# Finer-grained waits in the routing steps and gate projections, and the one-hot gate multiply moved to GpSimd with half-set buffers

A Trainium2 kernel in raw Bass, reviewed for correctness before it was run.

## The reference

~~~python
import jax
import jax.numpy as jnp
from jax import lax
import numpy as np
D_MODEL = 2048
BATCH = 1
SEQ = 512
DEPTH = 1
DEC_BATCH = 8
DEC_SEQ = 8
PAST_LEN = 4096
PAGE_SIZE = 128
CONV_CH = D_MODEL // 2
CONV_WIDTH = 31
GLA_HEADS = 4
GLA_DK = D_MODEL // 2 // GLA_HEADS
GLA_DV = D_MODEL // GLA_HEADS
GLA_KEY = GLA_HEADS * GLA_DK
GLA_VAL = GLA_HEADS * GLA_DV
GATE_RANK = 16
GATE_TEMP = 16.0
GLA_CHUNK = 64
PEER_HEADS = 8
PEER_NKEYS = 128
PEER_EXPERTS = PEER_NKEYS * PEER_NKEYS
PEER_QDIM = 256
PEER_TOPK = 16
PEER_BLOCK = 256
EPS = 1e-6
PROJ_SPLITS = (2 * CONV_CH, GLA_KEY, GLA_KEY, GLA_VAL, GLA_VAL, GATE_RANK, D_MODEL, D_MODEL)
PROJ_COLS = sum(PROJ_SPLITS)
kernel_name = 'conv_gla_gated_peer_step'
def _split_cols(z):
    idx = [int(i) for i in np.cumsum(PROJ_SPLITS)[:-1]]
    return jnp.split(z, idx, axis=-1)
def _rmsnorm(x, g):
    xf = x.astype(jnp.float32)
    y = xf * lax.rsqrt(jnp.mean(xf * xf, axis=-1, keepdims=True) + EPS)
    return (y * g.astype(jnp.float32)).astype(x.dtype)
def _layernorm(x, g, b):
    xf = x.astype(jnp.float32)
    mu = jnp.mean(xf, axis=-1, keepdims=True)
    var = jnp.mean(jnp.square(xf - mu), axis=-1, keepdims=True)
    y = (xf - mu) * lax.rsqrt(var + EPS)
    return (y * g.astype(jnp.float32) + b.astype(jnp.float32)).astype(x.dtype)
def _conv_branch(zc, conv_state, w_dw, b_dw, ln_g, ln_b, w_conv_out):
    a, gate = jnp.split(zc, 2, axis=-1)
    u = a * jax.nn.sigmoid(gate)
    ext = jnp.concatenate([conv_state.astype(u.dtype), u], axis=1)
    c = lax.conv_general_dilated(ext, w_dw[:, None, :].astype(u.dtype), window_strides=(1,), padding='VALID', dimension_numbers=('NWC', 'WIO', 'NWC'), feature_group_count=CONV_CH) + b_dw
    c = jax.nn.silu(_layernorm(c, ln_g, ln_b))
    return c @ w_conv_out, ext[:, ext.shape[1] - (CONV_WIDTH - 1):, :]
def _gla_recurrence(q, k, v, lg, s0):
    bsz, seq = q.shape[0], q.shape[1]
    blk = min(GLA_CHUNK, seq)
    n_blk = -(-seq // blk)
    seq_p = n_blk * blk
    def to_blocks(t):
        t = jnp.pad(t.astype(jnp.float32), ((0, 0), (0, seq_p - seq), (0, 0), (0, 0)))
        return t.reshape(bsz, n_blk, blk, t.shape[2], t.shape[3]).transpose(1, 0, 3, 2, 4)
    causal = jnp.tril(jnp.ones((blk, blk), dtype=bool))[:, :, None]
    def step(s, inp):
        qc, kc, vc, lc = inp
        b = jnp.cumsum(lc, axis=2)
        o_inter = jnp.einsum('bhtd,bhde->bhte', qc * jnp.exp(b), s)
        diff = b[:, :, :, None, :] - b[:, :, None, :, :]
        decay = jnp.exp(jnp.where(causal, diff, -jnp.inf))
        att = jnp.einsum('bhtd,bhsd,bhtsd->bhts', qc, kc, decay)
        o = o_inter + jnp.einsum('bhts,bhse->bhte', att, vc)
        b_last = b[:, :, -1:, :]
        s_new = jnp.exp(b_last[:, :, 0, :])[..., None] * s + jnp.einsum('bhsd,bhse->bhde', kc * jnp.exp(b_last - b), vc)
        return s_new, o
    s_fin, o = lax.scan(step, s0.astype(jnp.float32), (to_blocks(q), to_blocks(k), to_blocks(v), to_blocks(lg)))
    o = o.transpose(1, 0, 3, 2, 4).reshape(bsz, seq_p, GLA_HEADS, GLA_DV)[:, :seq]
    return o, s_fin
def _peer(h, wq, k1, k2, u_tab, v_tab):
    bsz, seq, dm = h.shape
    t = bsz * seq
    hf = h.reshape(t, dm)
    q = (hf @ wq).astype(jnp.float32).reshape(t, PEER_HEADS, 2, PEER_QDIM // 2)
    s1 = jnp.einsum('thd,nd->thn', q[:, :, 0], k1.astype(jnp.float32))
    s2 = jnp.einsum('thd,nd->thn', q[:, :, 1], k2.astype(jnp.float32))
    v1, i1 = lax.top_k(s1, PEER_TOPK)
    v2, i2 = lax.top_k(s2, PEER_TOPK)
    cand = (v1[..., :, None] + v2[..., None, :]).reshape(t, PEER_HEADS, PEER_TOPK * PEER_TOPK)
    cs, ci = lax.top_k(cand, PEER_TOPK)
    e = jnp.take_along_axis(i1, ci // PEER_TOPK, axis=-1) * PEER_NKEYS + jnp.take_along_axis(i2, ci % PEER_TOPK, axis=-1)
    g = jax.nn.softmax(cs, axis=-1)
    e = e.reshape(t, PEER_HEADS * PEER_TOPK)
    g = g.reshape(t, PEER_HEADS * PEER_TOPK).astype(h.dtype)
    blk = min(PEER_BLOCK, t)
    n_blk = -(-t // blk)
    pad = n_blk * blk - t
    hp = jnp.pad(hf, ((0, pad), (0, 0))).reshape(n_blk, blk, dm)
    ep = jnp.pad(e, ((0, pad), (0, 0))).reshape(n_blk, blk, PEER_HEADS * PEER_TOPK)
    gp = jnp.pad(g, ((0, pad), (0, 0))).reshape(n_blk, blk, PEER_HEADS * PEER_TOPK)
    def block(args):
        hb, eb, gb = args
        act = jax.nn.gelu(jnp.einsum('tkd,td->tk', u_tab[eb], hb))
        return jnp.einsum('tk,tkd->td', gb * act, v_tab[eb])
    out = lax.map(block, (hp, ep, gp)).reshape(n_blk * blk, dm)[:t]
    return out.reshape(bsz, seq, dm)
def _layer(x, conv_state, gla_state, norm1_g, w_in, w_a2, b_a, w_dw, b_dw, conv_ln_g, conv_ln_b, w_conv_out, gla_norm_g, w_gla_o, w_mix_out, norm2_g, peer_wq, peer_k1, peer_k2, peer_u, peer_v):
    bsz, seq = x.shape[0], x.shape[1]
    h = _rmsnorm(x, norm1_g)
    zc, zq, zk, zv, zr, za, zga, zgb = _split_cols(h @ w_in)
    a_out, conv_new = _conv_branch(zc, conv_state, w_dw, b_dw, conv_ln_g, conv_ln_b, w_conv_out)
    q = zq.reshape(bsz, seq, GLA_HEADS, GLA_DK) * (GLA_DK ** -0.5)
    k = zk.reshape(bsz, seq, GLA_HEADS, GLA_DK)
    v = zv.reshape(bsz, seq, GLA_HEADS, GLA_DV)
    lg = (jax.nn.log_sigmoid((za @ w_a2 + b_a).astype(jnp.float32)) / GATE_TEMP).reshape(bsz, seq, GLA_HEADS, GLA_DK)
    o, gla_new = _gla_recurrence(q, k, v, lg, gla_state)
    o = o * lax.rsqrt(jnp.mean(o * o, axis=-1, keepdims=True) + EPS)
    o = (o.reshape(bsz, seq, GLA_VAL) * gla_norm_g.astype(jnp.float32)).astype(x.dtype) * jax.nn.silu(zr)
    b_out = o @ w_gla_o
    merged = jax.nn.sigmoid(zga) * a_out + jax.nn.sigmoid(zgb) * b_out
    x = x + merged @ w_mix_out
    x = x + _peer(_rmsnorm(x, norm2_g), peer_wq, peer_k1, peer_k2, peer_u, peer_v)
    return x, conv_new, gla_new
def setup_inputs(seed: int = 0) -> dict:
    key = jax.random.key(seed)
    ks = jax.random.split(key, 23)
    def nrm(k, shape, scale):
        return jax.random.normal(k, shape, jnp.float32) * scale
    return {
        'x_prompt': nrm(ks[0], (BATCH, SEQ, D_MODEL), 1.0),
        'x_sample': nrm(ks[1], (DEC_BATCH, DEC_SEQ, D_MODEL), 1.0),
        'state_conv': nrm(ks[2], (DEPTH, DEC_BATCH, CONV_WIDTH - 1, CONV_CH), 0.5),
        'state_gla': nrm(ks[3], (DEPTH, DEC_BATCH, GLA_HEADS, GLA_DK, GLA_DV), 0.1),
        'norm1_g': 1.0 + nrm(ks[4], (DEPTH, D_MODEL), 0.02),
        'w_in': nrm(ks[5], (DEPTH, D_MODEL, PROJ_COLS), D_MODEL ** -0.5),
        'w_a2': nrm(ks[6], (DEPTH, GATE_RANK, GLA_KEY), GATE_RANK ** -0.5),
        'b_a': nrm(ks[7], (DEPTH, GLA_KEY), 0.01),
        'w_dw': nrm(ks[8], (DEPTH, CONV_WIDTH, CONV_CH), CONV_WIDTH ** -0.5),
        'b_dw': nrm(ks[9], (DEPTH, CONV_CH), 0.01),
        'conv_ln_g': 1.0 + nrm(ks[10], (DEPTH, CONV_CH), 0.02),
        'conv_ln_b': nrm(ks[11], (DEPTH, CONV_CH), 0.01),
        'w_conv_out': nrm(ks[12], (DEPTH, CONV_CH, D_MODEL), CONV_CH ** -0.5),
        'gla_norm_g': 1.0 + nrm(ks[13], (DEPTH, GLA_VAL), 0.02),
        'w_gla_o': nrm(ks[14], (DEPTH, GLA_VAL, D_MODEL), GLA_VAL ** -0.5),
        'w_mix_out': nrm(ks[15], (DEPTH, D_MODEL, D_MODEL), D_MODEL ** -0.5),
        'norm2_g': 1.0 + nrm(ks[16], (DEPTH, D_MODEL), 0.02),
        'peer_wq': nrm(ks[17], (DEPTH, D_MODEL, PEER_HEADS * PEER_QDIM), D_MODEL ** -0.5),
        'peer_k1': nrm(ks[18], (DEPTH, PEER_NKEYS, PEER_QDIM // 2), (PEER_QDIM // 2) ** -0.5),
        'peer_k2': nrm(ks[19], (DEPTH, PEER_NKEYS, PEER_QDIM // 2), (PEER_QDIM // 2) ** -0.5),
        'peer_u': nrm(ks[20], (DEPTH, PEER_EXPERTS, D_MODEL), D_MODEL ** -0.5),
        'peer_v': nrm(ks[21], (DEPTH, PEER_EXPERTS, D_MODEL), 0.5),
        'final_g': 1.0 + nrm(ks[22], (D_MODEL,), 0.02),
    }
def reference(x_prompt, x_sample, state_conv, state_gla, norm1_g, w_in, w_a2, b_a, w_dw, b_dw, conv_ln_g, conv_ln_b, w_conv_out, gla_norm_g, w_gla_o, w_mix_out, norm2_g, peer_wq, peer_k1, peer_k2, peer_u, peer_v, final_g):
    xp = x_prompt
    xs = x_sample
    nb = x_prompt.shape[0]
    conv_p, gla_p, conv_s, gla_s = [], [], [], []
    for l in range(DEPTH):
        params = (norm1_g[l], w_in[l], w_a2[l], b_a[l], w_dw[l], b_dw[l], conv_ln_g[l], conv_ln_b[l], w_conv_out[l], gla_norm_g[l], w_gla_o[l], w_mix_out[l], norm2_g[l], peer_wq[l], peer_k1[l], peer_k2[l], peer_u[l], peer_v[l])
        zero_conv = jnp.zeros((nb, CONV_WIDTH - 1, CONV_CH), x_prompt.dtype)
        zero_gla = jnp.zeros((nb, GLA_HEADS, GLA_DK, GLA_DV), jnp.float32)
        xp, cp, sp = _layer(xp, zero_conv, zero_gla, *params)
        xs, cs, ss = _layer(xs, state_conv[l], state_gla[l], *params)
        conv_p.append(cp.astype(state_conv.dtype))
        gla_p.append(sp.astype(state_gla.dtype))
        conv_s.append(cs.astype(state_conv.dtype))
        gla_s.append(ss.astype(state_gla.dtype))
    y_prompt = _rmsnorm(xp, final_g)
    y_sample = _rmsnorm(xs, final_g)
    return (y_prompt, y_sample, jnp.stack(conv_p), jnp.stack(gla_p), jnp.stack(conv_s), jnp.stack(gla_s))
_drawn_inputs = setup_inputs
def setup_inputs(seed=0):
    import zlib
    import numpy as np
    out = dict(_drawn_inputs(seed))
    spreads = {}
    factors = {'b_a': 5.567, 'b_dw': 2.856, 'conv_ln_b': 3.7, 'gla_norm_g': 2.69, 'final_g': 2.821}
    for name, (base, spread) in spreads.items():
        noise = np.random.default_rng([zlib.crc32(name.encode()), seed]).standard_normal(out[name].shape)
        drawn = base * np.exp(spread * noise) if base else spread * noise
        out[name] = jnp.asarray(drawn.astype(out[name].dtype))
    for name, factor in factors.items():
        out[name] = (out[name] * factor).astype(out[name].dtype)
    return out
~~~

## The kernel before

This version passed the check below.

Parts that the change does not touch are left out, as marked.

~~~python
from contextlib import ExitStack
import numpy as np
import concourse.bass as bass
from concourse import mybir
F32 = mybir.dt.float32
I32 = mybir.dt.int32
U32 = mybir.dt.uint32
ACT = mybir.ActivationFunctionType
ALU = mybir.AluOpType
AX = mybir.AxisListType
P = 128
D = 2048
SEQ, DEC_B, DEC_S = 512, 8, 8
NS = DEC_B * DEC_S
TOK = SEQ + NS
HALF = TOK // 2
KT = D // P
NT = SEQ // P
TT = NT + 1
CONV = 1024
CT = CONV // P
TAPS = 31
HIST = TAPS - 1
HEADS, DK, DV = 4, 256, 512
RANK = 16
PAIR = 256
EPS = 1e-6
PH, NKEY, TOPK, NEXP = 8, 128, 16, 16384
COL_A, COL_G, COL_Q, COL_K, COL_V, COL_R, COL_Z = 0, 1024, 2048, 3072, 4096, 6144, 8192
COL_GA, COL_GB = COL_Z + RANK, COL_Z + RANK + D
LEVELS = [64, 32, 16, 8, 4, 2, 1]
NL = len(LEVELS)
RING = 4
UNITS = 2 * TT
GT = 2
DT = TT - GT
D0 = GT * P
DN = TOK - D0
SLOTS = PH * TOPK
SET, STAGED = 8, 32
SETS = 8
NST = DN // STAGED
NG = NEXP // (2 * P)
STEPS = NG // PH
PER = 2 * GT * TOPK // STEPS
ROWS = PER * STEPS
QUADS = 8
NEG = -3.0e38
USE_X = 0
USE_HIST = 5
USE_CONV = 6
USE_TAIL = 14
USE_ZA1, USE_MEAN1, USE_VAR0 = 15, 16, 16
USE_HEAD, PER_HEAD = 17, 14
USE_GATE = USE_HEAD + HEADS * PER_HEAD
USE_MIX = USE_GATE + 32
USE_H2 = USE_MIX + 8
USE_RT = USE_H2 + TT
USE_WQ = USE_RT + DT
USE_SEL = USE_WQ + PH
USE_G = USE_SEL + 1
USE_V = USE_G + DN // SET // 2
USE_OUT = USE_V + NG * QUADS // 2
N_HEAD, N_GATE, N_MIX, N_WQ = 8, 32, 64, 72
# ... lines 65 to 71 left out
class Chain:
# ... lines 73 to 79 left out
    def __call__(self, ins):
        self.mark(ins)
        self.wait()
    def enter(self, i, per_trip, first=0):
        self.start, self.per = self.base + self.n, per_trip
        self.base, self.n = self.start - first * per_trip + i * per_trip, 0
# ... lines 86 to 88 left out
def trunk(nc, a, o):
    eng_passed.clear()
    ctx = ExitStack()
    with ctx:
        def sb(name, shape, dt=F32):
            return ctx.enter_context(nc.sbuf_tensor(name, shape, dt))
        def sem(name):
            return ctx.enter_context(nc.semaphore(name))
# ... lines 97 to 119 left out
        ARENA = nc.sbuf_bytes_remaining // 4 - 8
# ... lines 121 to 135 left out
        EXT = HIST + SEQ + DEC_B * (HIST + DEC_S)
# ... lines 137 to 144 left out
        merged, convg, gsigB, gsigA, part = layout((KT, TOK), (CT, TOK), (2, TOK), (2, TOK), (2, TOK))
        def part_of(buf, at, *shape):
            n = int(np.prod(shape))
            v = buf[:, at:at + n]
# ... lines 149 to 172 left out
        EACH = 7 * P + 2 * TOPK
        route_at = [4 * P + b * EACH for b in range(2)]
        sc2, cand, oh = ([part_of(work, r + off, *shape) for r in route_at] for off, shape in (
            (0, (2, NKEY)), (2 * P, (TOPK, TOPK)), (2 * P, (2, TOPK, TOPK))))
        cand2 = [part_of(work, r, TOPK * TOPK) for r in route_at]
        v12, i12f, ab, esel = ([part_of(work, r + 6 * P + n * 2 * TOPK, 2, TOPK) for r in route_at] for n in range(4))
        cs = [part_of(work, r + 7 * P, TOPK + 1) for r in route_at]
        gsum = part_of(work, 4 * P + 2 * EACH, PH)
        iota128 = part_of(work, 4 * P + 2 * EACH + PH, P)
        x2 = part_of(work, 0, 2, DN)
        WT = part_of(work, 2 * DN, 2, 2, DN)
        hidden, gelu_t, wexp = (part_of(work, 6 * DN + n * TOPK, TOPK) for n in range(3))
        assert at + 6 * DN + 3 * TOPK <= ARENA and at + 5 * P + 2 * EACH + PH <= ARENA, (at, ARENA)
        ohs = part_of(regB, GT * D, 2, 2, SET, P)
        stage = [part_of(arena, GT * D + st * P * STAGED, P, STAGED) for st in range(2)]
        uraw = wring[:, 0, :, :].rearrange("p k c -> p (k c)").rearrange("p (b d) -> p b d", b=2)
        UT = wring[:, 1, :, :].rearrange("p k c -> p (k c)").rearrange("p (n e) -> p n e", n=2 * KT)
        h2T = normT[:, :, D0:TOK]
        def vblock(pair, b):
            if pair == 0:
                return normT[:, b * KT // 2:(b + 1) * KT // 2, 0:PAIR]
            return regB[:, (GT + b) * D:(GT + b + 1) * D].rearrange("p (k c) -> p k c", c=PAIR)
        ps = ctx.enter_context(nc.psum_tensor("ps", [P, 2, 2, 512], F32))
        pm = ctx.enter_context(nc.psum_tensor("pm", [P, 4, 512], F32))
        gates_dram = nc.dram_tensor("gates", [NST, P, P * STAGED], F32, kind="Internal").ap()
        conv_dram = nc.dram_tensor("conv_spill", [P, CT * TOK], F32, kind="Internal").ap()
        def flat(s):
            return ps[:, s, :, :].rearrange("p b n -> p (b n)")
        def halves(s):
# ... lines 202 to 258 left out
            sem("ss2_done"), sem("ms2_ready"), sem("rms2_ready"), sem("h2_ready"), sem("h2T_ready"))
        qp_ready, keyscores_ready, routed, negmax_ready, softmax_ready, cs_free = (
            sem("qp_ready"), sem("keyscores_ready"), sem("routed"), sem("negmax_ready"), sem("softmax_ready"),
            sem("cs_free"))
        rows_used, gelu_arg, gelu_tanh, hidden_ready = (
            sem("rows_used"), sem("gelu_arg"), sem("gelu_tanh"), sem("hidden_ready"))
        accT_ready, iota_ready, sel_ready, selT_ready, onehot_ready, g_staged, stage_free = (
            sem("accT_ready"), sem("iota_ready"), sem("sel_ready"), sem("selT_ready"), sem("onehot_ready"), sem("g_staged"), sem("stage_free"))
        u_done, tr_done, ut_ready, sq_ready, arg_ready, tanh_ready, x1_ready, wt_ready, back_ready = (
            sem("u_done"), sem("tr_done"), sem("ut_ready"), sem("sq_ready"), sem("arg_ready"), sem("tanh_ready"),
            sem("x1_ready"), sem("wt_ready"), sem("back_ready"))
        idx_ready = sem("idx_ready")
        g_stored, gt_loaded, u_loaded, v_loaded = (
            [sem(f"{name}{k}") for k in range(2)] for name in ("g_stored", "gt_loaded", "u_loaded", "v_loaded"))
        rows_loaded = [sem(f"rows_loaded{k}") for k in range(RING)]
        fg_loaded, peer_done, ss3_done, ms3_ready, rms3_ready, y_ready, y_stored = (
            sem("fg_loaded"), sem("peer_done"), sem("ss3_done"), sem("ms3_ready"),
            sem("rms3_ready"), sem("y_ready"), sem("y_stored"))
        osq_ready, rms_done, gla_ready = sem("osq_ready"), sem("rms_done"), sem("gla_ready")
        block = ctx.enter_context(nc.Block())
        w_in = a["w_in"][0]
        @block.sync
        def _(sp):
            def load(slot, w, rows, col):
                k = rows // P
                sp.dma_start(wring[:, slot, 0:k, :],
                             w[:, bass.ds(col, PAIR)].rearrange("(k p) c -> p k c", p=P)).then_inc(w_loaded[slot], 16)
            for t in range(NT):
                sp.dma_start(x_in[:, t, :], a["x_prompt"][0, t * P:(t + 1) * P, :]).then_inc(x_loaded[t], 16)
            sp.dma_start(x_in[0:NS, NT, :], a["x_sample"].rearrange("b s d -> (b s) d")).then_inc(x_loaded[NT], 16)
            sp.dma_start(g1[:, :], a["norm1_g"].rearrange("o (k p) -> p (o k)", p=P),
                         allow_slow_non_contiguous=True).then_inc(g1_loaded, 16)
            load(0, w_in, D, COL_G)
            load(1, w_in, D, COL_A)
# ... lines 293 to 330 left out
            head_loads(HEADS - 1)
            wait(sp, ps_ready[0], head(HEADS - 1) + 8)
            load(0, w_in, D, COL_GB)
            wait(sp, ps_ready[0], head(HEADS - 1) + 10)
            load(1, a["w_gla_o"][0], D, 0)
            def gate_loads(i):
# ... lines 337 to 367 left out
            def u_load(g, b):
                sp.dma_start(uraw[:, b, :], a["peer_u"][0, bass.ds(g * 2 * P + b * P, P), :]).then_inc(u_loaded[b], 16)
            def gates_load(g, slot):
                sp.dma_start(gT[:, slot, :, :],
# ... lines 372 to 378 left out
            with sp.Fori(0, DN // (SET * SETS)) as r:
                for st in range(2):
                    wait(sp, g_staged, SETS * r + 4 * st + 4)
                    sp.dma_start(gates_dram[bass.ds(2 * r + st, 1), :, :].rearrange("o p c -> p (o c)"),
                                 stage[st].rearrange("p i n -> p (i n)")).then_inc(g_stored[st], 16)
                    wait(sp, g_stored[st], 16 * r + 16)
                    sp.sem_inc(stage_free, 1)
            gates_load(0, 0)
            def dense_loads(i, j, last=False):
                g = STEPS * i + j
                if not last:
# ... lines 390 to 412 left out
        def _(pool):
# ... lines 414 to 435 left out
            pool.dma_start(gln[:, :], a["conv_ln_g"].rearrange("o (k p) -> p (o k)", p=P),
                           allow_slow_non_contiguous=True).then_inc(const_loaded, 16)
            pool.dma_start(bln[:, :], a["conv_ln_b"].rearrange("o (k p) -> p (o k)", p=P),
                           allow_slow_non_contiguous=True).then_inc(const_loaded, 16)
            pool.dma_start(bdw[:, :], a["b_dw"].rearrange("o (k p) -> p (o k)", p=P),
                           allow_slow_non_contiguous=True).then_inc(const_loaded, 16)
            pool.dma_start(ggla[:, :], a["gla_norm_g"].rearrange("o (k p) -> p (o k)", p=P),
                           allow_slow_non_contiguous=True).then_inc(const_loaded, 16)
            for c in range(CT):
                pool.dma_start(wdw[:, c, :], a["w_dw"][0, :, c * P:(c + 1) * P].rearrange("j p -> p j"),
                               allow_slow_non_contiguous=True).then_inc(const_loaded, 16)
            pool.dma_start(wza[:, :, :], w_in[:, COL_Z:COL_Z + RANK].rearrange("(k p) c -> p k c", p=P)
                           ).then_inc(const_loaded, 16)
# ... lines 449 to 494 left out
            with pool.Fori(0, HEADS) as h:
# ... lines 496 to 510 left out
                pool.sem_inc(stores_done, 1)
            wait(pool, gla_ready, 4 * HEADS)
            pool.dma_start(convg[:, :, :].rearrange("p c t -> p (c t)"), conv_dram).then_inc(conv_back, 16)
            wait(pool, ps_ready[0], USE_MIX - 2)
            wait(pool, ps_ready[1], USE_MIX - 2)
            pool.dma_start(resid[:, 0:NT, :], a["x_prompt"][0].rearrange("(t p) d -> p t d", p=P)
                           ).then_inc(resid_loaded, 16)
            pool.dma_start(resid[0:NS, NT, :], a["x_sample"].rearrange("b s d -> (b s) d")).then_inc(resid_loaded, 16)
            wait(pool, merged_ready, D // PAIR + 1)
            pool.dma_start(g2, a["norm2_g"].partition_broadcast(P)).then_inc(g2_loaded, 16)
            for half, key in enumerate(("peer_k1", "peer_k2")):
                pool.dma_start(ktab[:, half, :], a[key][0, :, :]).then_inc(ktab_loaded, 16)
            pool.iota(iota128, pattern=[[1, P]], base=0, channel_multiplier=0,
                      allow_small_or_imprecise_dtypes=True).then_inc(iota_ready, 1)
            def gathers(i):
                for m in range(ROWS):
                    t, k = m // (2 * TOPK), m % (2 * TOPK)
                    if k == 0:
                        wait(pool, rows_used, ROWS * i + m + 1)
                        pool.tensor_copy(idx[:, t, :], idxs[:, t, bass.ds(i * TOPK, TOPK)]).then_inc(idx_ready, 1)
                        wait(pool, idx_ready, GT * i + t + 1)
                    wait(pool, rows_used, ROWS * i + m + 1)
                    pool.indirect_dma_start(
                        ring[:, m % RING, :], None, (a["peer_u"] if k < TOPK else a["peer_v"])[0],
                        bass.IndirectOffsetOnAxis(ap=idx[:, t, k % TOPK:k % TOPK + 1], axis=0),
                        bounds_check=NEXP - 1, oob_is_err=True).then_inc(rows_loaded[m % RING], 16)
            with pool.Fori(0, PH) as i:
                gathers(i)
# ... lines 539 to 542 left out
        def _(pe):
# ... lines 544 to 570 left out
            with pe.Fori(0, CT // 2) as i:
                for half in range(2):
                    pe.wait_ge(w_loaded[half], 16 * i + 16)
                    for j in range(2):
                        project(j, USE_CONV + 2 * i + half, j, half, normT)
# ... lines 576 to 688 left out
                    pe.wait_ge(ps_free[b % 2], u + 11 + b // 2)
                    for j in range(2):
                        last = pe.matmul(ps[:, b % 2, j, :], kdm[0:NS, b % 2, j * P:(j + 1) * P], vt[0:NS, NT, :],
                                         start=True, stop=True)
                    last.then_inc(ps_ready[b % 2], 1)
                pe.wait_ge(osq_ready, h + 1)
                for s in range(2):
                    pe.wait_ge(ps_free[s], u + 15)
                    for e in range(4):
                        last = pe.matmul(ps[:, s, 0, 0:HALF], ones[:, :], sq[:, e, s * HALF:(s + 1) * HALF],
                                         start=(e == 0), stop=(e == 3))
                    last.then_inc(ps_ready[s], 1)
            pe.wait_ge(conv_back, 16)
            pe.wait_ge(gla_ready, 4 * HEADS)
            with pe.Fori(0, D // PAIR) as i:
                for n, (src, kt) in enumerate(((normT, KT), (glaT, KT), (normT, KT), (convg, CT))):
                    pe.wait_ge(w_loaded[n % 2], 32 * i + 16 * (N_GATE // 2 + n // 2 + 1))
                    for j in range(2):
                        project(j, USE_GATE + 4 * i + n, j, n % 2, src, kt)
            pe.wait_ge(merged_ready, D // PAIR + 1)
            with pe.Fori(0, D // PAIR // 2) as i:
                for slot in range(2):
                    pe.wait_ge(w_loaded[slot], 16 * i + 16 * (N_MIX // 2 + 1))
                    project_tok(USE_MIX + 2 * i + slot, slot, merged)
            pe.wait_ge(ktab_loaded, 32)
            for half in range(2):
                last = pe.transpose(pm[:, 3, half * P:(half + 1) * P], ktab[:, half, :], ident[:, :])
            last.then_inc(kkT_ready, 1)
            for t in range(TT):
# ... lines 718 to 728 left out
            with pe.Fori(0, PH // 2) as i:
# ... lines 730 to 734 left out
                for unit in range(UNITS):
                    hh, t = unit // TT, unit % TT
                    wait(pe, routed, UNITS * i + max(unit - 7, 0) + 1)
                    rows = P if t < NT else NS
                    for half in range(2):
# ... lines 740 to 762 left out
            products_u(0)
            pe.wait_ge(sel_ready, DT)
            for s, tiles in ((0, (0, 1)), (1, (2,))):
                pe.wait_ge(ps_free[s], USE_SEL + 1)
                for t in tiles:
                    rows = P if t < NT - GT else NS
                    for kind in range(3):
                        at = (3 * (t % 2) + kind) * P
                        last = pe.transpose(flat(s)[:, at:at + rows], seld[0:rows, t, kind, :], ident[0:rows, 0:rows])
                last.then_inc(ps_ready[s], 1)
            with pe.Fori(0, DN // (SET * SETS)) as r:
                for j in range(SETS):
                    wait(pe, onehot_ready, SETS * r + j + 1)
                    wait(pe, ps_free[j % 2], USE_G + 4 * r + j // 2 + 1)
                    for n in range(SET):
                        last = pe.matmul(flat(j % 2)[:, n * P:(n + 1) * P], ohs[:, j % 2, 1, n, :],
                                         ohs[:, j % 2, 0, n, :], start=True, stop=True)
                    last.then_inc(ps_ready[j % 2], 1)
            def products_v(g, par, q):
                if q == 0:
                    wait(pe, wt_ready, g + 1)
                    wait(pe, v_loaded[par], 16 * (g - par) + 32)
                wait(pe, ps_free[q % 2], USE_V + 4 * g + q // 2 + 1)
                for h in range(2):
                    for b in range(2):
                        last = pe.matmul(ps[:, q % 2, h, 0:DN], vblock(par, b)[:, q, h * P:(h + 1) * P],
                                         WT[:, par, b, :], start=(b == 0), stop=(b == 1))
                last.then_inc(ps_ready[q % 2], 1)
            def dense(i, j, first=False, final=False):
                g = STEPS * i + j
                if not first:
# ... lines 794 to 819 left out
        def _(act):
# ... lines 821 to 852 left out
            def keep_sums(i):
                wait(act, conv_done, 4 * i + 4 + 1)
                for j in range(2):
                    nc.scalar.activation(conv[:, bass.ds(2 * i + j, 1), :], acc[:, j:j + 1, :], ACT.Identity,
                                         bias=bdw[:, bass.ds(2 * i + j, 1)]).then_inc(conv_kept, 1)
            def taps_of(i):
                nc.scalar.activation(wcur[:, :, :], wdw[:, bass.ds(2 * i, 2), :], ACT.Copy).then_inc(wcur_ready, 1)
            taps_of(0)
            gates(0)
# ... lines 862 to 866 left out
            for k, (s, use, n) in enumerate([(0, USE_TAIL, HIST), (1, USE_TAIL, 4 * HIST), (0, USE_TAIL + 1, 4 * HIST)]):
                wait(act, ps_ready[s], use + 1)
                nc.scalar.activation(tails[0:n, k, :], flat(s)[0:n, :], ACT.Copy).then_inc(tail_ready, 1)
                wait(act, tail_ready, k + 1)
                act.sem_inc(ps_free[s], 1)
# ... lines 872 to 895 left out
            with act.Fori(0, HEADS) as h:
# ... lines 897 to 918 left out
                for s in range(2):
                    wait(act, ps_ready[s], u + 4)
                    nc.scalar.activation(bT[:, s, :], flat(s)[:, 0:TOK], ACT.Copy).then_inc(b_ready, 1)
                    wait(act, b_ready, 2 * h + s + 1 + 1)
                    act.sem_inc(ps_free[s], 1)
# ... lines 924 to 948 left out
                def v_keep(p):
                    wait(act, ps_ready[0], u + 5 + p)
                    nc.scalar.activation(vt[:, 0:NT, p * PAIR:(p + 1) * PAIR],
                                         flat(0).rearrange("p (t c) -> p t c", t=NT), ACT.Copy).then_inc(v_ready, 1)
                    wait(act, v_ready, 4 * h + 2 * p + 1)
                    act.sem_inc(ps_free[0], 1)
# ... lines 955 to 983 left out
                wait(act, ps_ready[1], u + 14)
                nc.scalar.activation(sq[:, :, :], glaT[:, bass.ds(4 * h, 4), :], ACT.Square).then_inc(osq_ready, 1)
                for s in range(2):
                    wait(act, ps_ready[s], u + 15)
# ... lines 988 to 992 left out
            step.leave(HEADS)
            wait(act, gla_ready, 4 * HEADS)
            wait(act, stores_done, HEADS + 1)
            with act.Fori(0, D // PAIR) as i:
                for n, (dst, ready, used) in enumerate(((gsigB, gateB_ready, mergedB_ready),
# ... lines 998 to 1131 left out
        def _(dve):
# ... lines 1133 to 1135 left out
            for t in range(TT):
                rows = P if t < NT else NS
                dve.wait_ge(act_step, t + 1)
                dve.tensor_scalar(small[0:rows, TT + t:TT + t + 1], small[0:rows, t:t + 1], 1.0 / D, EPS,
                                  ALU.mult, ALU.add).then_inc(ss_ready, 1)
                dve.wait_ge(rms_ready, t + 1)
                step(dve.reciprocal(small[0:rows, 2 * TT + t:2 * TT + t + 1], small[0:rows, TT + t:TT + t + 1]))
# ... lines 1143 to 1196 left out
            dve.wait_ge(centered, 1)
            dve.tensor_scalar(th(mean_s[:, :]), halves(0), 1.0 / CONV, EPS, ALU.mult, ALU.add).then_inc(sd_ready, 1)
            dve.wait_ge(sd_ready, 2)
            dve.sem_inc(ps_free[0], 1)
# ... lines 1201 to 1206 left out
            dve.scalar_tensor_tensor(out=conv[:, :, :], in0=sq_ln[:, :, :], scalar=1.0, in1=conv[:, :, :],
                                     op0=ALU.add, op1=ALU.mult).then_inc(silu_ready, 1)
            dve.wait_ge(spilled, 16)
            dve.wait_ge(tail_stored, 48)
# ... lines 1211 to 1213 left out
            with dve.Fori(0, HEADS) as h:
# ... lines 1215 to 1261 left out
                def attention(c):
# ... lines 1263 to 1271 left out
                    dve.tensor_reduce(att[0:n, 0:n], masked[0:n, lo:NL + 1, 0:n].rearrange("p l t -> p t l"), AX.X,
                                      ALU.add).then_inc(att_ready, 1)
                    dve.wait_ge(att_ready, TT * h + c + 1 + 1)
                dve.wait_ge(q_ready, 2 * h + 2)
# ... lines 1276 to 1279 left out
                for c in range(NT):
# ... lines 1281 to 1284 left out
                    dve.scalar_tensor_tensor(out=th(rs[:, c, :]), in0=th(rs[:, c, :]), scalar=1.0, in1=halves(0),
                                             op0=ALU.add, op1=ALU.mult).then_inc(rsilu_ready, 1)
                    dve.wait_ge(rsilu_ready, 4 * h + c + 1)
                    dve.sem_inc(ps_free[0], 1)
# ... lines 1289 to 1303 left out
                for b in range(DEC_B):
# ... lines 1305 to 1309 left out
                    for j in range(2):
                        dve.scalar_tensor_tensor(out=sring[:, b % 4, j, :], in0=sring[:, b % 4, j, :],
                                                 scalar=dec[:, j, b:b + 1], in1=ps[:, b % 2, j, :], op0=ALU.mult,
                                                 op1=ALU.add).then_inc(st_updated, 1)
                    dve.wait_ge(st_updated, 2 * DEC_B * h + 2 * b + 2)
                    dve.sem_inc(ps_free[b % 2], 1)
# ... lines 1316 to 1319 left out
                for e in range(4):
                    dve.scalar_tensor_tensor(out=glaT[:, bass.ds(4 * h + e, 1), :].rearrange("p a t -> p (a t)"),
                                             in0=glaT[:, bass.ds(4 * h + e, 1), :].rearrange("p a t -> p (a t)"),
                                             scalar=ggla[:, bass.ds(4 * h + e, 1)], in1=rs[:, e, :],
                                             op0=ALU.mult, op1=ALU.mult).then_inc(gla_ready, 1)
                dve.wait_ge(gla_ready, 4 * h + 4)
            step.leave(HEADS)
            dve.wait_ge(stores_done, HEADS + 1)
            with dve.Fori(0, D // PAIR) as i:
                for n, (gate, ready, done) in enumerate(((gsigB, gateB_ready, mergedB_ready),
# ... lines 1330 to 1332 left out
                    for j in range(2):
# ... lines 1334 to 1337 left out
                        dve.scalar_tensor_tensor(out=dst, in0=th(gate[:, j, :]), scalar=1.0, in1=halves(j),
                                                 op0=ALU.add, op1=ALU.mult).then_inc(done, 1)
                        dve.wait_ge(done, 2 * i + j + 1 + 1)
                        dve.sem_inc(ps_free[j], 1)
                dve.tensor_tensor(merged[:, bass.ds(2 * i, 2), :], merged[:, bass.ds(2 * i, 2), :], part[:, :, :],
                                  ALU.add).then_inc(merged_ready, 1)
            dve.wait_ge(resid_loaded, 32)
            with dve.Fori(0, D // PAIR) as i:
# ... lines 1346 to 1354 left out
            for t in range(TT):
                rows = P if t < NT else NS
                dve.wait_ge(ss2_done, t + 1)
                dve.tensor_scalar(small[0:rows, TT + t:TT + t + 1], small[0:rows, t:t + 1], 1.0 / D, EPS,
                                  ALU.mult, ALU.add).then_inc(ms2_ready, 1)
            dve.wait_ge(rms2_ready, TT)
            for t in range(TT):
                rows = P if t < NT else NS
                step(dve.reciprocal(small[0:rows, 2 * TT + t:2 * TT + t + 1], small[0:rows, TT + t:TT + t + 1]))
                dve.scalar_tensor_tensor(out=h2[0:rows, t, :], in0=resid[0:rows, t, :],
                                         scalar=small[0:rows, 2 * TT + t:2 * TT + t + 1], in1=g2[0:rows, :],
                                         op0=ALU.mult, op1=ALU.mult).then_inc(h2_ready, 1)
            dve.wait_ge(h2_ready, TT)
            dve.wait_ge(kk_ready, 1)
            def route(i, pair):
                units = [(b, 2 * pair + b, P if (2 * pair + b) % TT < NT else NS) for b in range(2)]
                scores = [key_scores(u, n) for _, u, n in units]
                def each(op):
                    for b, u, n in units:
                        step.mark(op(b, n))
                    step.wait()
                def each_half(op):
                    for b, u, n in units:
                        for a_ in range(2):
                            step.mark(op(b, n, a_))
                    step.wait()
                def cands(b, n):
                    return cand[b][0:n, :, :].rearrange("p a b -> p (a b)")
                wait(dve, keyscores_ready, UNITS * i + 2 * pair + 2 + 1)
                each_half(lambda b, n, a_: dve.max(v12[b][0:n, a_, 0:8], scores[b][:, a_, :]))
                each_half(lambda b, n, a_: dve.max_index(i12[0:n, b, a_, 0:8], v12[b][0:n, a_, 0:8],
                                                         scores[b][:, a_, :]))
                each_half(lambda b, n, a_: dve.match_replace(sc2[b][0:n, a_, :], v12[b][0:n, a_, 0:8],
                                                             scores[b][:, a_, :], NEG))
                each_half(lambda b, n, a_: dve.max(v12[b][0:n, a_, 8:16], sc2[b][0:n, a_, :]))
                each_half(lambda b, n, a_: dve.max_index(i12[0:n, b, a_, 8:16], v12[b][0:n, a_, 8:16],
                                                         sc2[b][0:n, a_, :]))
                each(lambda b, n: dve.tensor_tensor(
                    cand[b][0:n, :, :], v12[b][0:n, 0, :].unsqueeze(2).to_broadcast([n, TOPK, TOPK]),
                    v12[b][0:n, 1, :].unsqueeze(1).to_broadcast([n, TOPK, TOPK]), ALU.add))
                wait(dve, softmax_ready, UNITS * i + 2 * pair + 1)
                each(lambda b, n: dve.max(cs[b][0:n, 0:8], cands(b, n)))
                each(lambda b, n: dve.max_index(ci[0:n, b, 0:8], cs[b][0:n, 0:8], cands(b, n)))
                each(lambda b, n: dve.match_replace(cand2[b][0:n, :], cs[b][0:n, 0:8], cands(b, n), NEG))
                each(lambda b, n: dve.max(cs[b][0:n, 8:16], cand2[b][0:n, :]))
                for b, _, n in units:
                    dve.tensor_scalar(cs[b][0:n, TOPK:TOPK + 1], cs[b][0:n, 0:1], -1.0, None, ALU.mult
                                      ).then_inc(negmax_ready, 1)
                each(lambda b, n: dve.max_index(ci[0:n, b, 8:16], cs[b][0:n, 8:16], cand2[b][0:n, :]))
                for b, _, n in units:
                    step.mark(dve.tensor_copy(i12f[b][0:n, :, :], i12[0:n, b, :, :]))
                    step.mark(dve.tensor_scalar(abi[0:n, b, 0, :], ci[0:n, b, :], 4, None, ALU.logical_shift_right))
                    step.mark(dve.tensor_scalar(abi[0:n, b, 1, :], ci[0:n, b, :], TOPK - 1, None, ALU.bitwise_and))
                step.wait()
                each(lambda b, n: dve.tensor_copy(ab[b][0:n, :, :], abi[0:n, b, :, :]))
                each(lambda b, n: dve.tensor_tensor(
                    oh[b][0:n, :, :, :], ab[b][0:n, :, :].unsqueeze(3).to_broadcast([n, 2, TOPK, TOPK]),
                    iota16[0:n, :].unsqueeze(1).unsqueeze(1).to_broadcast([n, 2, TOPK, TOPK]), ALU.is_equal))
                each(lambda b, n: dve.tensor_tensor(
                    oh[b][0:n, :, :, :], oh[b][0:n, :, :, :],
                    i12f[b][0:n, :, :].unsqueeze(2).to_broadcast([n, 2, TOPK, TOPK]), ALU.mult))
                each(lambda b, n: dve.tensor_reduce(esel[b][0:n, :, :], oh[b][0:n, :, :, :], AX.X, ALU.add))
                for b, u, n in units:
                    t = u % TT
                    cols = bass.ds((2 * i + u // TT) * TOPK, TOPK)
                    if t < GT:
                        dve.scalar_tensor_tensor(out=idxs[:, t, cols], in0=esel[b][:, 0, :], scalar=float(NKEY),
                                                 in1=esel[b][:, 1, :], op0=ALU.mult, op1=ALU.add).then_inc(routed, 1)
                    else:
                        dve.tensor_tensor(seld[0:n, t - GT, 0:2, cols], esel[b][0:n, :, :],
                                          ones[0:n, 0:2 * TOPK].rearrange("p (a k) -> p a k", a=2), ALU.mult
                                          ).then_inc(routed, 1)
                wait(dve, routed, UNITS * i + 2 * pair + 2 + 1)
            with dve.Fori(0, PH // 2) as i:
                step.enter(i, (5 * 4 + 6 * 2 + 6 + 4 * 2) * (UNITS // 2))
                for pair in range(UNITS // 2):
# ... lines 1431 to 1436 left out
                step(dve.tensor_reduce(gsum[0:n, :], gates, AX.X, ALU.add))
                step(dve.reciprocal(gsum[0:n, :], gsum[0:n, :]))
                step(dve.tensor_scalar(gsum[0:n, :], gsum[0:n, :], 0.5, None, ALU.mult))
                last = dve.tensor_tensor(gates, gates, gsum[0:n, :].unsqueeze(2).to_broadcast([n, PH, TOPK]), ALU.mult)
                if t < GT:
                    step(last)
                else:
                    last.then_inc(sel_ready, 1)
                    wait(dve, sel_ready, t - GT + 1)
            wait(dve, iota_ready, 1)
            wait(dve, selT_ready, DT)
            with dve.Fori(0, DN // (SET * SETS)) as r:
                for j in range(SETS):
                    n0 = SET * SETS * r + SET * j
                    wait(dve, ps_ready[j % 2], USE_G + 4 * r + j // 2)
                    dve.tensor_tensor(ohs[:, j % 2, 1, :, :], iota128.unsqueeze(1).to_broadcast([P, SET, P]),
                                      selT[:, 1, bass.ds(n0, SET)].unsqueeze(2).to_broadcast([P, SET, P]),
                                      ALU.is_equal)
                    for n in range(SET):
                        last = dve.scalar_tensor_tensor(out=ohs[:, j % 2, 0, n, :], in0=iota128,
                                                        scalar=selT[:, 0, bass.ds(n0 + n, 1)],
                                                        in1=selT[:, 2, bass.ds(n0 + n, 1)].to_broadcast([P, P]),
                                                        op0=ALU.is_equal, op1=ALU.mult)
                    last.then_inc(onehot_ready, 1)
            wait(dve, stage_free, NST + 2)
            dve.sem_inc(rows_used, RING)
            def gathered(i, j, r):
                m = PER * j + r
                t, k = m // (2 * TOPK), m % (2 * TOPK)
                tile = ring[:, m % RING, :]
                if k < TOPK:
                    dve.wait_ge(rows_loaded[m % RING], 16 * (ROWS // RING) * i + 16 * (m // RING) + 16)
                    dve.tensor_tensor_reduce(out=tile, in0=tile, in1=h2[:, t, :], scale=1.0, scalar=0.0,
                                             op0=ALU.mult, op1=ALU.add, accum_out=hidden[:, k:k + 1]
                                             ).then_inc(rows_used, 1)
                else:
                    wait(dve, rows_used, ROWS * i + m + RING)
                    dve.wait_ge(rows_loaded[m % RING], 16 * (ROWS // RING) * i + 16 * (m // RING) + 16)
                    dve.scalar_tensor_tensor(out=resid[:, t, :], in0=tile, scalar=wexp[:, k - TOPK:k - TOPK + 1],
                                             in1=resid[:, t, :], op0=ALU.mult, op1=ALU.add).then_inc(rows_used, 1)
            def add_v(g, q):
                dve.wait_ge(ps_ready[q % 2], USE_V + 4 * g + q // 2 + 1)
                dve.tensor_tensor(accT[:, 2 * q:2 * q + 2, :], ps[:, q % 2, :, 0:DN], accT[:, 2 * q:2 * q + 2, :],
                                  ALU.add).then_inc(ps_free[q % 2], 1)
            def weights(i, j, first=False):
                g = STEPS * i + j
                def add(*qs):
                    for q in qs:
                        if not first:
# ... lines 1486 to 1493 left out
                dve.scalar_tensor_tensor(out=x2[:, :, :], in0=x2[:, :, :], scalar=1.0, in1=pm[:, 0:2, 0:DN],
                                         op0=ALU.add, op1=ALU.mult).then_inc(arg_ready, 1)
                add(1, 2)
                dve.wait_ge(tanh_ready, g + 1)
                dve.scalar_tensor_tensor(out=x2[:, :, :], in0=x2[:, :, :], scalar=1.0, in1=pm[:, 0:2, 0:DN],
                                         op0=ALU.add, op1=ALU.mult).then_inc(x1_ready, 1)
                add(3)
                wait(dve, x1_ready, g + 1)
# ... lines 1502 to 1535 left out
            for t in range(TT):
                rows = P if t < NT else NS
                dve.wait_ge(ss3_done, t + 1)
                dve.tensor_scalar(small[0:rows, TT + t:TT + t + 1], small[0:rows, t:t + 1], 1.0 / D, EPS,
                                  ALU.mult, ALU.add).then_inc(ms3_ready, 1)
            dve.wait_ge(rms3_ready, TT)
            for t in range(TT):
# ... lines 1543 to 1547 left out
_INS = ['x_prompt', 'x_sample', 'state_conv', 'state_gla', 'norm1_g', 'w_in', 'w_a2', 'b_a', 'w_dw', 'b_dw',
        'conv_ln_g', 'conv_ln_b', 'w_conv_out', 'gla_norm_g', 'w_gla_o', 'w_mix_out', 'norm2_g', 'peer_wq',
        'peer_k1', 'peer_k2', 'peer_u', 'peer_v', 'final_g']
_OUTS = [(1, 512, 2048), (8, 8, 2048), (1, 1, 30, 1024), (1, 1, 4, 256, 512), (1, 8, 30, 1024), (1, 8, 4, 256, 512)]
def kernel(**inputs):
# ... lines 1553 to 1558 left out
    for name in _INS:
        x = _np.ascontiguousarray(inputs[name])
        arrays[f"in_{name}"] = x
        ins[name] = nc.dram_tensor(f"in_{name}", x.shape, _mybir.dt.from_np(x.dtype), kind="ExternalInput").ap()
    outs = [nc.dram_tensor(f"out_{i}", s, _mybir.dt.float32, kind="ExternalOutput").ap() for i, s in enumerate(_OUTS)]
# ... lines 1564 to 1567 left out
~~~

## The change

The change shortens three stalls. In the expert routing on VectorE, each step for one of the two interleaved units now waits only for that unit's previous step, so the other unit's instruction stays in flight. The one-hot build becomes one wide compare per four tokens on VectorE, with the gate weight multiplied in on GpSimd through four half-set slots, and TensorE consumes a half as soon as it is gated. TensorE also starts the first gate projection before the GLA output and the reloaded convolution result are ready, because that projection reads neither.

~~~diff
--- before.py
+++ after.py
@@ -182,9 +182,9 @@
         x2 = part_of(work, 0, 2, DN)
         WT = part_of(work, 2 * DN, 2, 2, DN)
         hidden, gelu_t, wexp = (part_of(work, 6 * DN + n * TOPK, TOPK) for n in range(3))
         assert at + 6 * DN + 3 * TOPK <= ARENA and at + 5 * P + 2 * EACH + PH <= ARENA, (at, ARENA)
-        ohs = part_of(regB, GT * D, 2, 2, SET, P)
+        ohs = part_of(regB, GT * D, 4, 2, SET // 2 * P).rearrange("p s k (n i) -> p s k n i", n=SET // 2)
         stage = [part_of(arena, GT * D + st * P * STAGED, P, STAGED) for st in range(2)]
         uraw = wring[:, 0, :, :].rearrange("p k c -> p (k c)").rearrange("p (b d) -> p b d", b=2)
         UT = wring[:, 1, :, :].rearrange("p k c -> p (k c)").rearrange("p (n e) -> p n e", n=2 * KT)
         h2T = normT[:, :, D0:TOK]
@@ -267,8 +267,9 @@
         u_done, tr_done, ut_ready, sq_ready, arg_ready, tanh_ready, x1_ready, wt_ready, back_ready = (
             sem("u_done"), sem("tr_done"), sem("ut_ready"), sem("sq_ready"), sem("arg_ready"), sem("tanh_ready"),
             sem("x1_ready"), sem("wt_ready"), sem("back_ready"))
         idx_ready = sem("idx_ready")
+        gated_ready = sem("gated_ready")
         g_stored, gt_loaded, u_loaded, v_loaded = (
             [sem(f"{name}{k}") for k in range(2)] for name in ("g_stored", "gt_loaded", "u_loaded", "v_loaded"))
         rows_loaded = [sem(f"rows_loaded{k}") for k in range(RING)]
         fg_loaded, peer_done, ss3_done, ms3_ready, rms3_ready, y_ready, y_stored = (
@@ -521,8 +522,15 @@
             for half, key in enumerate(("peer_k1", "peer_k2")):
                 pool.dma_start(ktab[:, half, :], a[key][0, :, :]).then_inc(ktab_loaded, 16)
             pool.iota(iota128, pattern=[[1, P]], base=0, channel_multiplier=0,
                       allow_small_or_imprecise_dtypes=True).then_inc(iota_ready, 1)
+            wait(pool, selT_ready, DT)
+            with pool.Fori(0, DN // (SET * SETS)) as r:
+                for half in range(2 * SETS):
+                    wait(pool, onehot_ready, 2 * SETS * r + half + 1)
+                    pool.tensor_tensor(ohs[:, half % 4, 0, :, :], ohs[:, half % 4, 0, :, :],
+                                       selT[:, 2, bass.ds(SET * SETS * r + SET // 2 * half, SET // 2)].unsqueeze(
+                                           2).to_broadcast([P, SET // 2, P]), ALU.mult).then_inc(gated_ready, 1)
             def gathers(i):
                 for m in range(ROWS):
                     t, k = m // (2 * TOPK), m % (2 * TOPK)
                     if k == 0:
@@ -697,12 +705,14 @@
                     for e in range(4):
                         last = pe.matmul(ps[:, s, 0, 0:HALF], ones[:, :], sq[:, e, s * HALF:(s + 1) * HALF],
                                          start=(e == 0), stop=(e == 3))
                     last.then_inc(ps_ready[s], 1)
-            pe.wait_ge(conv_back, 16)
-            pe.wait_ge(gla_ready, 4 * HEADS)
             with pe.Fori(0, D // PAIR) as i:
                 for n, (src, kt) in enumerate(((normT, KT), (glaT, KT), (normT, KT), (convg, CT))):
+                    if n == 1:
+                        pe.wait_ge(gla_ready, 4 * HEADS)
+                    if n == 3:
+                        pe.wait_ge(conv_back, 16)
                     pe.wait_ge(w_loaded[n % 2], 32 * i + 16 * (N_GATE // 2 + n // 2 + 1))
                     for j in range(2):
                         project(j, USE_GATE + 4 * i + n, j, n % 2, src, kt)
             pe.wait_ge(merged_ready, D // PAIR + 1)
@@ -771,13 +781,15 @@
                         last = pe.transpose(flat(s)[:, at:at + rows], seld[0:rows, t, kind, :], ident[0:rows, 0:rows])
                 last.then_inc(ps_ready[s], 1)
             with pe.Fori(0, DN // (SET * SETS)) as r:
                 for j in range(SETS):
-                    wait(pe, onehot_ready, SETS * r + j + 1)
                     wait(pe, ps_free[j % 2], USE_G + 4 * r + j // 2 + 1)
                     for n in range(SET):
-                        last = pe.matmul(flat(j % 2)[:, n * P:(n + 1) * P], ohs[:, j % 2, 1, n, :],
-                                         ohs[:, j % 2, 0, n, :], start=True, stop=True)
+                        half = 2 * j + n // (SET // 2)
+                        if n % (SET // 2) == 0:
+                            wait(pe, gated_ready, 2 * SETS * r + half + 1)
+                        last = pe.matmul(flat(j % 2)[:, n * P:(n + 1) * P], ohs[:, half % 4, 1, n % (SET // 2), :],
+                                         ohs[:, half % 4, 0, n % (SET // 2), :], start=True, stop=True)
                     last.then_inc(ps_ready[j % 2], 1)
             def products_v(g, par, q):
                 if q == 0:
                     wait(pe, wt_ready, g + 1)
@@ -1368,21 +1380,22 @@
             dve.wait_ge(kk_ready, 1)
             def route(i, pair):
                 units = [(b, 2 * pair + b, P if (2 * pair + b) % TT < NT else NS) for b in range(2)]
                 scores = [key_scores(u, n) for _, u, n in units]
-                def each(op):
+                def each(op, before=1):
                     for b, u, n in units:
+                        step.wait(1 if b else before)
                         step.mark(op(b, n))
-                    step.wait()
-                def each_half(op):
+                def each_half(op, first=False):
                     for b, u, n in units:
+                        if not first:
+                            step.wait(2)
                         for a_ in range(2):
                             step.mark(op(b, n, a_))
-                    step.wait()
                 def cands(b, n):
                     return cand[b][0:n, :, :].rearrange("p a b -> p (a b)")
                 wait(dve, keyscores_ready, UNITS * i + 2 * pair + 2 + 1)
-                each_half(lambda b, n, a_: dve.max(v12[b][0:n, a_, 0:8], scores[b][:, a_, :]))
+                each_half(lambda b, n, a_: dve.max(v12[b][0:n, a_, 0:8], scores[b][:, a_, :]), first=True)
                 each_half(lambda b, n, a_: dve.max_index(i12[0:n, b, a_, 0:8], v12[b][0:n, a_, 0:8],
                                                          scores[b][:, a_, :]))
                 each_half(lambda b, n, a_: dve.match_replace(sc2[b][0:n, a_, :], v12[b][0:n, a_, 0:8],
                                                              scores[b][:, a_, :], NEG))
@@ -1390,9 +1403,9 @@
                 each_half(lambda b, n, a_: dve.max_index(i12[0:n, b, a_, 8:16], v12[b][0:n, a_, 8:16],
                                                          sc2[b][0:n, a_, :]))
                 each(lambda b, n: dve.tensor_tensor(
                     cand[b][0:n, :, :], v12[b][0:n, 0, :].unsqueeze(2).to_broadcast([n, TOPK, TOPK]),
-                    v12[b][0:n, 1, :].unsqueeze(1).to_broadcast([n, TOPK, TOPK]), ALU.add))
+                    v12[b][0:n, 1, :].unsqueeze(1).to_broadcast([n, TOPK, TOPK]), ALU.add), before=2)
                 wait(dve, softmax_ready, UNITS * i + 2 * pair + 1)
                 each(lambda b, n: dve.max(cs[b][0:n, 0:8], cands(b, n)))
                 each(lambda b, n: dve.max_index(ci[0:n, b, 0:8], cs[b][0:n, 0:8], cands(b, n)))
                 each(lambda b, n: dve.match_replace(cand2[b][0:n, :], cs[b][0:n, 0:8], cands(b, n), NEG))
@@ -1401,21 +1414,22 @@
                     dve.tensor_scalar(cs[b][0:n, TOPK:TOPK + 1], cs[b][0:n, 0:1], -1.0, None, ALU.mult
                                       ).then_inc(negmax_ready, 1)
                 each(lambda b, n: dve.max_index(ci[0:n, b, 8:16], cs[b][0:n, 8:16], cand2[b][0:n, :]))
                 for b, _, n in units:
+                    step.wait(3 if b else 1)
                     step.mark(dve.tensor_copy(i12f[b][0:n, :, :], i12[0:n, b, :, :]))
                     step.mark(dve.tensor_scalar(abi[0:n, b, 0, :], ci[0:n, b, :], 4, None, ALU.logical_shift_right))
                     step.mark(dve.tensor_scalar(abi[0:n, b, 1, :], ci[0:n, b, :], TOPK - 1, None, ALU.bitwise_and))
-                step.wait()
-                each(lambda b, n: dve.tensor_copy(ab[b][0:n, :, :], abi[0:n, b, :, :]))
+                each(lambda b, n: dve.tensor_copy(ab[b][0:n, :, :], abi[0:n, b, :, :]), before=3)
                 each(lambda b, n: dve.tensor_tensor(
                     oh[b][0:n, :, :, :], ab[b][0:n, :, :].unsqueeze(3).to_broadcast([n, 2, TOPK, TOPK]),
                     iota16[0:n, :].unsqueeze(1).unsqueeze(1).to_broadcast([n, 2, TOPK, TOPK]), ALU.is_equal))
                 each(lambda b, n: dve.tensor_tensor(
                     oh[b][0:n, :, :, :], oh[b][0:n, :, :, :],
                     i12f[b][0:n, :, :].unsqueeze(2).to_broadcast([n, 2, TOPK, TOPK]), ALU.mult))
                 each(lambda b, n: dve.tensor_reduce(esel[b][0:n, :, :], oh[b][0:n, :, :, :], AX.X, ALU.add))
                 for b, u, n in units:
+                    step.wait(1 - b)
                     t = u % TT
                     cols = bass.ds((2 * i + u // TT) * TOPK, TOPK)
                     if t < GT:
                         dve.scalar_tensor_tensor(out=idxs[:, t, cols], in0=esel[b][:, 0, :], scalar=float(NKEY),
@@ -1445,20 +1459,17 @@
                     wait(dve, sel_ready, t - GT + 1)
             wait(dve, iota_ready, 1)
             wait(dve, selT_ready, DT)
             with dve.Fori(0, DN // (SET * SETS)) as r:
-                for j in range(SETS):
-                    n0 = SET * SETS * r + SET * j
-                    wait(dve, ps_ready[j % 2], USE_G + 4 * r + j // 2)
-                    dve.tensor_tensor(ohs[:, j % 2, 1, :, :], iota128.unsqueeze(1).to_broadcast([P, SET, P]),
-                                      selT[:, 1, bass.ds(n0, SET)].unsqueeze(2).to_broadcast([P, SET, P]),
-                                      ALU.is_equal)
-                    for n in range(SET):
-                        last = dve.scalar_tensor_tensor(out=ohs[:, j % 2, 0, n, :], in0=iota128,
-                                                        scalar=selT[:, 0, bass.ds(n0 + n, 1)],
-                                                        in1=selT[:, 2, bass.ds(n0 + n, 1)].to_broadcast([P, P]),
-                                                        op0=ALU.is_equal, op1=ALU.mult)
-                    last.then_inc(onehot_ready, 1)
+                for half in range(2 * SETS):
+                    j = half // 2
+                    if half % 2 == 0:
+                        wait(dve, ps_ready[j % 2], USE_G + 4 * r + j // 2)
+                    dve.tensor_tensor(ohs[:, half % 4, :, :, :],
+                                      iota128.unsqueeze(1).unsqueeze(1).to_broadcast([P, 2, SET // 2, P]),
+                                      selT[:, 0:2, bass.ds(SET * SETS * r + SET // 2 * half, SET // 2)].unsqueeze(
+                                          3).to_broadcast([P, 2, SET // 2, P]), ALU.is_equal).then_inc(onehot_ready, 1)
+            wait(dve, onehot_ready, 2 * DN // SET)
             wait(dve, stage_free, NST + 2)
             dve.sem_inc(rows_used, RING)
             def gathered(i, j, r):
                 m = PER * j + r
~~~

## The check

The check is the build for the chip, then a run in the instruction-level simulator with its race detector on. The run must end, and the outputs must be finite and agree with the reference within bounds. The ways it can end:

A. it passes
B. a data race: two accesses to the same memory (SBUF, PSUM or DRAM) that nothing orders, a PSUM bank conflict among them
C. a semaphore race: a wait that different increments can meet, or an increment or clear that is not ordered with a wait and can change what the wait sees
D. deadlock or hang: instructions wait on each other for ever, whether the build finds the cycle, the simulator stops, or the run times out
E. NaN or inf turns up in an output or on the way
F. wrong values: finite, but they differ from the reference by more than the check allows
G. a read of memory that was never written or still holds another tile's data, or an access out of bounds
H. the build refuses the kernel: no space, an operand or instruction that the hardware rules do not allow, or a check of the builder such as low-precision accumulation
I. the chip stops the program with an error

## The review, before the run

**Routing waits, the riskiest part.** `step.wait(k)` is read as "all marks except the last k". The body of `Chain.wait` is not shown.
- `each_half`, b=0: the last two marks are b=1's, so `wait(2)` proves b=0's predecessors done. At b=1 the last two are b=0's new ones, so b=1's predecessors are done.
- `cand` uses `before=2` after the last `each_half`, then 1. This is correct.
- The block of three uses `step.wait(3 if b else 1)`, and the following `ab` copy uses `before=3`. Both match the marks between.
- The final block uses `step.wait(1 - b)`. Its b=0 instruction is not marked, and `wait(0)` at b=1 covers the last reduce.
- Marks per pair are 20+12+6+8 = 46, the figure in `step.enter`. Waited values never decrease.
- `first=True` is safe, because each pair ends with a wait on `routed`, issued after every mark is proven.

**Aliases in routing.** `cand2` reuses `sc2`, whose last readers (the second `max_index`) are proven before `cand` is written. `oh` covers `cand`, whose readers are proven by the later waits. The two units use separate `route_at` areas or separate `b` slices.

**`negmax_ready`.** The negation is no longer preceded by a wait for `dve.max(cs[b][0:n, 8:16], ...)`, yet ScalarE presumably reads all of `cs`. The negation reads column 0 and writes column 16, so it does not touch columns 8–15. For ScalarE, the increment on a later VectorE compute instruction covers earlier VectorE compute instructions. The passing version relied on this too: its `tensor_tensor` into `ohs` had no increment, and TensorE read it after the last instruction's `onehot_ready`.

**Key scores in PSUM.** `routed` for b=0 still follows all score reads of both units in program order. TensorE's reuse of the score banks is therefore no earlier in substance.

**One-hot slots.** `ohs` is 4·2·512 = 4096 elements, as before. Set J uses slots 2J%4 and 2J%4+1, the same pair as set J−2. The VectorE wait `USE_G + 4 * r + j // 2` means set J−2's matmuls are done, which covers both halves, so waiting on even halves only is enough. A trip has 16 halves, a multiple of 4, so slots line up across the 5 trips.

**Chain of semaphores.** VectorE raises `onehot_ready` once per half (80 in all). GpSimd waits for `2 * SETS * r + half + 1`, multiplies in place and raises `gated_ready`. TensorE waits for the same count. Plane 1 is ordered through GpSimd. GpSimd's in-place write is ordered before VectorE's reuse through TensorE's `ps_ready`. `2 * DN // SET` is 80. There is no cycle: VectorE runs two sets ahead, then waits on completed matmuls.

**GpSimd's place in its stream.** After the iota it previously blocked on `rows_used`, which VectorE raises only after `stage_free`. The new loop delays nothing others need. `selT` is guarded by `wait(pool, selT_ready, DT)`. It is an SBUF tensor by its use, since `ps` is reused at once for the products. Later reuse of its memory or of `ohs` still follows TensorE.

**Shapes and values.** The compare has free dims [2, 4, 128], three as in `oh`. The largest slice is 316+4 = 320 = `DN`. Plane 0 becomes equality times `selT[:, 2]`, the same product as before. All eight matmuls write disjoint 128-column ranges, with `start=True` and no accumulation.

**Gate projections.** n=0 reads `normT` and weight slot 0 only. `glaT` is first read at n=1, after `gla_ready` ≥ 16, and `convg` at n=3, after `conv_back`. PSUM reuse should remain guarded by the `ps_free` wait in `project` (body not shown). ScalarE and VectorE keep their own `gla_ready` and `stores_done` waits before writing the arena, and `convg` is disjoint from `merged`, `gsigB`, `gsigA` and `part`. The conv reload's own wait is on `gla_ready`, and no earlier wait in GpSimd's stream needs a gate projection, so no cycle forms.

**Least trusted place:** the partial `step.wait` counts around `negmax_ready`, together with the unseen signature of `Chain.wait`.

Chances: A 86%, B 5%, C 1%, D 2%, E 1%, F 2%, G 1%, H 2%, I 0%.

Forecast: A

## The result

The version passed the check.

## Which parts matter

Each of these was run through the same check:

- the change without its part at lines 525 to 705 (from `def gathers(i):`) of the kernel before: deadlocked ("DeadlockException: Deadlock detected! / simulate(): machine quiescent with 5 timeline(s) still parked — deadlock: /   core 0 I-11242: parked on SemWait { wait: SyncWait { sync_type: semaphore, id: 107, ant_name: Some("ps_ready0"), wait_mode: sem_ge_reg, wait_value: None, wait_reg: Some("DVE_tmp_11239") }, receive_overhead_ns: 11 }")
- the change without its part at lines 775 to 1380 (from `wait(pe, onehot_ready, SETS * r + j + 1)`) of the kernel before: was refused by the build ("IndexError: index 4 for dimension 3 is out of range [0, 4) for [128, 4, 2, 4, 128]. Note bass does not support negative indexing. /   line 1572, in kernel: trunk(nc, ins, outs) /   line 550, in trunk: @block.tensor")
- the change without its part at lines 1418 to 1460 (from `t = u % TT`) of the kernel before: was refused by the build ("AssertionError: tensor_tensor free size mismatch: AP[0] has 512 elements per partition, AP[1] has 1024 elements per partition /   line 1577, in kernel: trunk(nc, ins, outs) /   line 1143, in trunk: @block.vector")

## Why

**Half-set slots.** `ohs` now has four slots of four tokens each. One set of eight tokens uses two slots, so a slot pair returns every second set.

- VectorE's compare raises `onehot_ready`.
- GpSimd waits with `wait(pool, onehot_ready, 2 * SETS * r + half + 1)`, multiplies plane 0 in place and raises `gated_ready`.
- TensorE waits for the same count of `gated_ready`, and its last matmul of a set raises `ps_ready[j % 2]`.
- VectorE overwrites the pair only after `wait(dve, ps_ready[j % 2], USE_G + 4 * r + j // 2)`, which covers the set two before.

A trip has 16 halves, so the slots line up over the 5 trips, and 80 halves match `2 * DN // SET`. If TensorE still waited on `onehot_ready`, its read of plane 0 would race with GpSimd's in-place multiply (not run).

**The three sides belong together.** Without the part that holds the GpSimd loop, the program deadlocked.

- In code order, TensorE's `wait(pe, gated_ready, ...)` stands before the matmul that raises `ps_ready`. No instruction in that variant raises `gated_ready`, so TensorE cannot finish set 0.
- VectorE's loop fills sets 0 and 1. At set 2 of the first trip it waits on `ps_ready[0]` for `USE_G + 1`, which set 0 had to raise.
- The tool printed one of five parked timelines, a wait on `ps_ready0` whose register name is `DVE_tmp_11239`. That fits this wait, but the required value was not printed.

Without TensorE's part, the old index `n` reaches 4 in a dimension of 4, and the build refuses it. Without VectorE's part, a 512-element half meets a 1024-element compare, and the build refuses it.

**Routing waits.** `step.wait(k)` appears to wait for all marks but the last k; its body is not shown. Under that reading, each unit waits for its own previous step:

- In `each_half`, the two marks left open are always the other unit's.
- Before the three copies, `step.wait(3 if b else 1)` leaves open the other unit's `max_index` for b=0, and b=0's three new marks for b=1. A 4 at b=1 would leave that unit's own `max_index` into `ci` unproven (not run).
- The `ab` copy uses `before=3`, which leaves b=1's three open. A 4 would leave the `abi` write that b=0 reads unproven (not run).
- `step.wait(1 - b)` covers each unit's reduce: for b=0 it leaves only b=1's reduce open, and for b=1 no mark; the final instructions carry `routed` and not a mark.

The marks still number 46 a pair, so the base that `step.enter` advances each trip stays right.

**`negmax_ready`.** The negation now starts without a wait for the second `dve.max` into `cs`. It touches columns 0 and 16 only, and its increment follows that `max` on the same engine. The earlier version used the same ordering: its compare into `ohs` had no increment, and TensorE read it after a later instruction's `onehot_ready`.

**Gate projections.** `glaT` is first read at `n == 1`, behind `gla_ready`, and `convg` at `n == 3`, behind `conv_back`. Putting the first wait at `n == 2` would take away the direct guard of the `glaT` read. Whether the `ps_free` wait in `project`, behind ScalarE's own `gla_ready` wait, would still order that read cannot be told from the lines shown (not run).

**Values.** Plane 0 is still equality times `selT[:, 2]`, and the matmuls write disjoint 128-column ranges.

**Not settled.** No run isolates the routing waits or the early gate projection. The latter was left out only together with the GpSimd loop, and that run deadlocked for another reason. The part left out in the second run also held the new `each` and `each_half`, and the part left out in the third seems to begin with `step.wait(1 - b)`, but both runs stopped at the build. For these, only the pass of the whole version speaks.

## On a chip

The pass leaves open whether, on silicon, the completion of a later VectorE instruction covers the writes of an earlier one that the reader does not wait on itself. That would be needed if ScalarE, whose code here is not shown, reads columns 8 to 15 of `cs` behind `negmax_ready`. The Trainium skill's page "VectorE: DVE Perf Modes" reports stale same-engine reads when two VectorE instructions have no wait between them, but it does not state this cross-engine case, so nothing shown settles it.

## The review in hindsight

The forecast was right. The deciding step was working out, per unit, which marks each `step.wait(k)` leaves open, and then checking the total: "Marks per pair are 20+12+6+8 = 46, the figure in `step.enter`."

The one-hot part was closed the same way, by following `onehot_ready`, `gated_ready` and `ps_ready` round the ring and finding the slot pair equal to that of "set J−2". The deadlock of the variant without the GpSimd loop agrees with that chain.

The review named the partial `step.wait` counts around `negmax_ready` as the least trusted place, and supported the `negmax_ready` ordering with the earlier version's use of the same kind of ordering, rather than assuming it. No real flaw shows. It also said openly that the body of `Chain.wait` was unseen.

## What to carry to other kernels

When a stage of a buffer ring moves to another engine, move the consumer's wait to the new last writer's semaphore and check that the overwrite is still ordered behind the consumer. The producer, middle engine and consumer must change together: with the middle engine's loop left out here the program deadlocked, and with either other side left out the build refused the shapes. Count slots, increments and waits over all trips. After a pass, a left-out run that stops early says nothing about the other edits in the same part.
